# A change to a kernel

A Trainium2 kernel in raw Bass. Each change is traced through the code before it is run; then its result is given, and at the end why.

## The inputs

From the reference program:

~~~python
D_MODEL = 1024
BATCH = 1
SEQ = 2048
DEPTH = 1
DEC_BATCH = 8
DEC_SEQ = 1
PAST_LEN = 4096
PAGE_SIZE = 128
GLA_HEADS = 4
GLA_DV = D_MODEL // 2 // GLA_HEADS
GLA_DK = GLA_DV // 2
GLA_WIDTH = GLA_HEADS * GLA_DV
GLA_KWIDTH = GLA_HEADS * GLA_DK
GLA_RANK = 16
GLA_TAU = 16.0
GLA_CHUNK = 64
SWA_HEADS = 8
SWA_HD = 64
SWA_KV_HEADS = 2
SWA_GROUP = SWA_HEADS // SWA_KV_HEADS
SWA_WIDTH = SWA_HEADS * SWA_HD
SWA_KVWIDTH = SWA_KV_HEADS * SWA_HD
WINDOW = 128
MIX_WIDTH = GLA_WIDTH + SWA_WIDTH
EPS = 1e-6
NEG_INF = -1e30
SPLITS = (GLA_KWIDTH, GLA_KWIDTH, GLA_WIDTH, GLA_WIDTH, GLA_RANK,
          SWA_WIDTH, SWA_KVWIDTH, SWA_KVWIDTH, SWA_WIDTH)
IN_WIDTH = sum(SPLITS)
SPLIT_POINTS = [int(o) for o in np.cumsum(SPLITS)[:-1]]
kernel_name = "hymba_gla_swa_sink_step"
_drawn_inputs = setup_inputs
def setup_inputs(seed: int = 0) -> dict:
    key = jax.random.key(seed)
    ks = jax.random.split(key, 16)
    w_buf = min(WINDOW, PAST_LEN)
    f32 = jnp.float32
    return {
        "x_prompt": jax.random.normal(ks[0], (BATCH, SEQ, D_MODEL), f32),
        "x_sample": jax.random.normal(ks[1], (DEC_BATCH, DEC_SEQ, D_MODEL), f32),
        "state_gla": 0.5 * jax.random.normal(ks[2], (DEPTH, DEC_BATCH, GLA_HEADS, GLA_DK, GLA_DV), f32),
        "cache_win_k": jax.random.normal(ks[3], (DEPTH, DEC_BATCH, w_buf, SWA_KV_HEADS, SWA_HD), f32),
        "cache_win_v": jax.random.normal(ks[4], (DEPTH, DEC_BATCH, w_buf, SWA_KV_HEADS, SWA_HD), f32),
        "norm_in": 1.0 + 0.01 * jax.random.normal(ks[5], (DEPTH, D_MODEL), f32),
        "w_in": jax.random.normal(ks[6], (DEPTH, D_MODEL, IN_WIDTH), f32) * D_MODEL ** -0.5,
        "w_gate_up": jax.random.normal(ks[7], (DEPTH, GLA_RANK, GLA_KWIDTH), f32) * GLA_RANK ** -0.5,
        "b_gate": 0.1 * jax.random.normal(ks[8], (DEPTH, GLA_KWIDTH), f32),
        "gla_norm": 1.0 + 0.01 * jax.random.normal(ks[9], (DEPTH, GLA_DV), f32),
        "attn_sinks": 0.5 * jax.random.normal(ks[10], (DEPTH, SWA_HEADS), f32),
        "w_out": jax.random.normal(ks[11], (DEPTH, MIX_WIDTH, D_MODEL), f32) * MIX_WIDTH ** -0.5,
        "norm_f": 1.0 + 0.01 * jax.random.normal(ks[12], (D_MODEL,), f32),
    }
def setup_inputs(seed=0):
    import zlib
    import numpy as np
    out = dict(_drawn_inputs(seed))
    spreads = {}
    factors = {'norm_in': 3.645, 'gla_norm': 40.334, 'attn_sinks': 64.0, 'norm_f': 33.31}
    for name, (base, spread) in spreads.items():
        noise = np.random.default_rng([zlib.crc32(name.encode()), seed]).standard_normal(out[name].shape)
        drawn = base * np.exp(spread * noise) if base else spread * noise
        out[name] = __import__('jax').numpy.asarray(drawn.astype(out[name].dtype))
    for name, factor in factors.items():
        out[name] = (out[name] * factor).astype(out[name].dtype)
    return out
~~~

## The kernel

This version passes the check below. Parts that the changes do not touch are left out, as marked.

~~~python
from contextlib import ExitStack
import concourse.bass as bass
from concourse import mybir
F32 = mybir.dt.float32
F16 = mybir.dt.float16
BF16 = mybir.dt.bfloat16
I32 = mybir.dt.int32
ALU = mybir.AluOpType
ACT = mybir.ActivationFunctionType
AX = mybir.AxisListType
P = 128
D = 1024
DT = D // P
# ... lines 14 to 18 left out
HG, DK, DV = 4, 64, 128
FT = HG * DK // P
KVH, GRP, HD = 2, 4, 64
RANK = 16
GROUPS = [("gqk", 512), ("sq", 512), ("sklow", 272), ("gv", 512), ("gg", 512), ("sg", 512)]
COL = {}
_c = 0
for _name, _n in GROUPS:
    COL[_name] = _c
    _c += _n
IN_W = _c
OUT_GROUPS = 2
NG = len(GROUPS) + OUT_GROUPS
LEVELS = (64, 32, 16, 8)
LEAF = 8
LEAF_FLOOR = -20.0
U_SCALE = float(2 ** 10)
W_TOP = float(2 ** 15)
# ... lines 37 to 45 stand in the diff
class Tile:
    def __init__(self, off, j=None):
        self.off, self.j = off, j
        self.p = off % 2
    @property
    def n(self):
        return self.off if self.j is None else self.j * 2 + self.off
    def __add__(self, d):
        return Tile(self.off + d, self.j)
    @property
    def static(self):
        return self.j is None
    @property
    def tokens(self):
        return NS if self.static and self.off == NT else P
    @property
    def sample(self):
        return self.static and self.off == NT
class Events:
# ... lines 65 to 68 left out
    def wait(self, eng, name, t):
        if not (t.static and t.off < 0):
            eng.wait_ge(self.sem, self.at(name, t))
class Ring:
# ... lines 73 to 80 left out
    def _in_head(self, t):
        return t.static and t.off < 2
# ... lines 83 to 117 left out
def hymba_step_kernel(nc, xT_d, xq_d, xsT_d, xs_d, w_d, gin_d, gout_d, wgu_d, bg_d, sink_d, normf_d, normfT_d,
                      state_d, kcT_d, vc_d, sinks_s_d, ident_d, tri_d, lvl_d, leafscan_d, band_d, older_d, window_d,
                      y_d, ys_d, Sp_d, kp_d, vp_d, Ss_d, ksT_d, vs_d):
    with ExitStack() as ctx:
# ... lines 122 to 136 left out
        gv = sb("gla_v", [P, 2, HG * DV])
        sq = sb("win_q", [P, 2, GRP, P])
        kwin = sb("win_k", [P, 2, 2 * P])
        vwin = sb("win_v", [P, 2, 2, P])
        glow = sb("g_low", [P, 2, RANK])
        S_bd = sb("gla_state", [P, FT, 2, DV])
# ... lines 143 to 180 left out
        sink = sb("sinks", [P, 8])
        nsink = sb("neg_sinks", [P, 8])
# ... lines 183 to 185 left out
        inv = sb("inv_scale", [P, NG])
# ... lines 187 to 192 left out
        amax = sb("row_max", [P, 4])
# ... lines 194 to 210 left out
        w_lo_done = sem("w_lo_done")
        w_lo_pool = sem("w_lo_pool")
# ... lines 213 to 215 left out
        init = sem("init_done")
        pj = Ring(banks[0:2], sem("proj_full"), {"act": sem("proj_freed_act"), "dve": sem("proj_freed_dve")},
                  [("bc", "dve"), ("gqk", "act"), ("sq", "act"), ("sklow", "dve"), ("gv", "dve"),
                   ("gg", "act"), ("sg", "act")],
                  [("bc", "dve"), ("gqk", "act"), ("sq", "act"), ("sklow", "dve"), ("gv", "dve"), ("low", "act"),
# ... lines 221 to 223 left out
                  [("bc", 0), ("sklow", 0), ("bc", 1), ("gqk", 0), ("sklow", 1), ("gqk", 1), ("sq", 0), ("sq", 1),
                   ("gv", 0), ("gv", 1), ("gg", 0), ("sg", 0), ("gg", 1), ("sg", 1)])
# ... lines 226 to 243 left out
        dve_o = Events(sem("dve_out"), ["sg", "amw", "oms", "on0", "on1", "orstd", "gg", "am", "amc", "rsc", "gsc0",
# ... lines 245 to 250 left out
        smp = {"act": Events(sem("sample_act"), ["az", "ez", "l1", "a", "exp", "oln", "oexp", "hln", "hexp"]),
               "dve": Events(sem("sample_dve"), [
                   "mz", "km", "qz", "q2", "la", "kT", "qsz", "qs", "mx0", "mx", "nm", "esi", "sum", "den", "rden",
                   "pn", "sq", "n0", "n1", "rstd", "on", "gg", "am", "amc", "rsc", "rscs", "og", "hi", "lo",
# ... lines 255 to 290 left out
        def w_slice(g, w_in, w_out):
            if g < len(GROUPS):
                return w_in[:, :, COL[GROUPS[g][0]]:COL[GROUPS[g][0]] + GROUPS[g][1]]
            c = (g - len(GROUPS)) * D // OUT_GROUPS
            return w_out[:, :, c:c + D // OUT_GROUPS]
        def group_width(g):
            return GROUPS[g][1] if g < len(GROUPS) else D // OUT_GROUPS
        def staged(i):
            return stage[STAGE_OF[i]][:, 0:DT * group_width(PREP[i])].rearrange("p (d c) -> p d c", d=DT)
        def wait_staged(eng, i):
            eng.wait_ge(w_in_sem[STAGE_OF[i]], 16 * (STAGE_OF[:i].count(STAGE_OF[i]) + 1))
# ... lines 302 to 317 left out
        def _(sp):
            def load_x(t):
                n = t.tokens
                if not (t.static and t.off < 1):
# ... lines 322 to 327 left out
                if not (t.static and t.off < 1):
                    act_u.wait(sp, "ssq", t + -1)
                src = xs_d if t.sample else xq_d[bass.ds(t.n, 1)].rearrange("a p c -> (a p) c")
                sp.dma_start(xq[0:n, :], src).then_inc(xq_in, 16)
            def load_w(i):
                g = PREP[i]
                n = group_width(g)
                off = DT * (COL[GROUPS[g][0]] if g < len(GROUPS) else IN_W + (g - len(GROUPS)) * D // OUT_GROUPS)
                before = [b for b in range(i) if STAGE_OF[b] == STAGE_OF[i]]
                if before:
                    sp.wait_ge(w_hi_done, 2 * (before[-1] + 1))
                    sp.wait_ge(w_lo_done, before[-1] + 1)
                    sp.wait_ge(w_lo_pool, before[-1] + 1)
                sp.dma_start(staged(i).rearrange("p d c -> p (d c)"), w_d[:, off:off + DT * n]
                             ).then_inc(w_in_sem[STAGE_OF[i]], 16)
# ... lines 343 to 358 stand in the diff
            sp.wait_ge(w_hi_done, 2 * NG)
            def body(t):
                n = t.tokens
                if not (t.static and t.off == 0):
                    sp.wait_ge(y_out, t.n * 16)
                sp.dma_start(xres, xq_d[bass.ds(t.n, 1)].rearrange("a p c -> (a p) c")).then_inc(xres_in, 16)
                if not (t.static and t.off + 2 > NT):
                    load_x(t + 2)
                dve_o.wait(sp, "y", t)
                sp.dma_start(y_d[bass.ds(t.n, 1)].rearrange("a p c -> (a p) c"), xres).then_inc(y_out, 16)
            iterations(sp, body)
            t, s = Tile(NT - 1), Tile(NT)
            sp.wait_ge(y_out, t.n * 16)
            sp.dma_start(xres, xq_d[bass.ds(t.n, 1)].rearrange("a p c -> (a p) c")).then_inc(xres_in, 16)
# ... lines 373 to 379 left out
            for kv in range(KVH):
                sp.dma_start(kp_d[kv], kwin[HD * kv:HD * kv + HD, t.p, P:2 * P]).then_inc(tail_out, 16)
            sp.dma_start(vp_d, vwin[:, t.p, 1, :]).then_inc(tail_out, 16)
# ... lines 383 to 385 left out
            for h in range(HG):
                r, f = DK * (h % 2), h // 2
                sp.dma_start(Sp_d[h], S_bd[r:r + DK, f, h % 2, :]).then_inc(tail_out, 16)
# ... lines 389 to 400 left out
        def _(pe):
# ... lines 402 to 428 left out
            def proj_rest(t, name, d0, d1=DT):
                mm = rows(t, pj.bank(name, t), 0, COL[name], 512, d0, d1)
                if d1 == DT:
                    mm.then_inc(pj.full, 1)
            def bound(i):
                pe.wait_ge(w_row, i + 1)
                nc.tensor.matmul(accG[:, i:i + 1], ones[:, :].broadcast_to([P, P]), wcol[:, 0:1],
                                 start=True, stop=True).then_inc(w_bound, 1)
            def proj(t, name, d1=DT):
                if t.static and t.off <= 1:
                    i = PREP.index([g for g, _ in GROUPS].index(name))
                    pe.wait_ge(w_lo_done, i + 1)
                    pe.wait_ge(w_lo_pool, i + 1)
                pj.wait_free(pe, name, t)
                dve_u.wait(pe, "lo", t)
                bank = pj.bank(name, t)
                if name == "gqk":
                    mm = features(t, bank, 0, COL[name], 4)
                elif name == "sq":
                    mm = features(t, bank, 0, COL[name], 4)
                elif name == "gates":
                    mm = features(t, bank, 0, COL["gg"], DT, step=NS)
                elif name == "sklow":
                    features(t, bank, 0, COL[name], 1)
                    mm = rows(t, bank, P, COL[name] + P, P + RANK)
                else:
                    mm = rows(t, bank, 0, COL[name], 512, 0, d1)
                if d1 == DT:
                    mm.then_inc(pj.full, 1)
            def scores(t, pair):
                units = [f"s{2 * pair + h}" for h in range(KVH)]
                for name in units:
                    at_ring.wait_free(pe, name, t)
                if pair == 0:
                    pj.wait_freed(pe, "sq", t)
                    pj.wait_freed(pe, "sklow", t)
                    if not (t.static and t.off == 0):
                        win_kept.wait(pe, "win", t + -1)
                for i in range(2):
                    for h, name in enumerate(units):
                        r = h * HD
                        mm = nc.tensor.matmul(at_ring.bank(name, t)[:, i * 2 * P:(i + 1) * 2 * P],
                                              sq[r:r + HD, t.p, 2 * pair + i, :], kwin[r:r + HD, t.p, :],
                                              start=True, stop=True)
                        if i == 1:
                            mm.then_inc(at_ring.full, 1)
# ... lines 475 to 482 left out
            def values(t, u):
                if u == 0 and not (t.static and t.off == 0):
                    dve_o.wait(pe, "sg", t + -1)
                tr.wait_freed(pe, f"pt{u}", t)
                h = u % 2
                for i in range(2):
                    c = (u // 2 * 2 + i) * P + h * HD
                    for kb in range(2):
                        mm = nc.tensor.matmul(accS[:, c:c + HD], PT[:, u % 2, i, kb, :],
                                              vwin[:, t.p, kb, h * HD:h * HD + HD], start=kb == 0, stop=kb == 1)
                mm.then_inc(pe_pv.sem, 1)
            def turn_low(t):
                tr.wait_free(pe, "glT", t)
                pj.wait_freed(pe, "sklow", t)
                nc.tensor.transpose(tr.bank("glT", t)[0:RANK, 0:P], glow[:, t.p, :], ident[:, :]).then_inc(tr.full, 1)
            def gate_up(t):
                tr.wait_free(pe, "z", t)
                tr.wait_freed(pe, "glT", t)
                bank = tr.bank("z", t)
                for f in range(FT):
                    mm = nc.tensor.matmul(bank[:, f * P:f * P + P], wgu[:, f * P:f * P + P], glT[:, :],
                                          start=True, stop=True)
                mm.then_inc(tr.full, 1)
# ... lines 506 to 532 left out
            def gla_out(t):
                if not (t.static and t.off == 0):
                    dve_o.wait(pe, "gg", t + -1)
                    tr.wait_freed(pe, "SU", t + -1)
                at_ring.wait_freed(pe, "L2", t)
                pj.wait_freed(pe, "gv", t)
                for f in range(FT):
                    nc.tensor.matmul(accG[:, f * 2 * DV:(f + 1) * 2 * DV], EX[:, S_INTER, f, :],
                                     S_bd[:, f].rearrange("p h c -> p (h c)"), start=f == 0, stop=False,
                                     skip_group_check=True)
                for h in range(HG):
                    mm = nc.tensor.matmul(accG[:, h * DV:h * DV + DV], AT[:, h, :],
                                          gv[:, t.p, h * DV:h * DV + DV], start=False, stop=h == HG - 1,
                                          skip_group_check=True)
                mm.then_inc(pe_o.sem, 1)
            def state_update(t):
# ... lines 549 to 551 left out
                for h in range(HG):
                    r, f = DK * (h % 2), h // 2
                    mm = nc.tensor.matmul(bank[r:r + DK, f * DV:f * DV + DV], KST[:, h * DK:h * DK + DK],
                                          gv[:, t.p, h * DV:h * DV + DV], start=True, stop=True)
# ... lines 556 to 566 left out
            def out_proj(t, g):
# ... lines 568 to 570 left out
                if g == 0:
                    tr.wait_freed(pe, "og1", t)
                    if t.static and t.off == 0:
                        pe.wait_ge(w_lo_done, NG)
                        pe.wait_ge(w_lo_pool, NG)
# ... lines 576 to 606 left out
            def s_outer(r):
                bank = s_begin(f"kv{r}")
                after(pe, "dve_km")
                for b in range(2):
                    for h in range(HG):
                        c, o = (2 * b + h // 2) * DV, DK * (h % 2)
                        mm = nc.tensor.matmul(bank[o:o + DK, c:c + DV], s_km[:, 2 * r + b, h * DK:h * DK + DK],
                                              gv[0:NS, S.p, h * DV:h * DV + DV], start=True, stop=True)
# ... lines 615 to 640 left out
                after(pe, step)
                nc.tensor.matmul(bank[:, 0:src.shape[1]], ones[:, :].broadcast_to([P, P]), src, start=True, stop=True
                                 ).then_inc(pj.full, 1)
            def s_out_proj():
                bank = s_begin("y")
                after(pe, "dve_lo")
                for k in range(DT):
                    c = k * P
                    mm = split_product(bank[:, k * NS:k * NS + NS],
                                       [(wo_hi[:, f, c:c + P], wo_lo[:, f, c:c + P], s_ogh[:, f, :], s_ogl[:, f, :])
                                        for f in range(DT)])
                mm.then_inc(pj.full, 1)
            pe.wait_ge(ones_set, 1)
            bc(Tile(0))
# ... lines 655 to 690 stand in the diff
                scores(t, 1)
                values(t, 0)
                values(t, 1)
                if not early:
# ... lines 695 to 712 stand in the diff
                proj_rest(nxt, "sg", 5)
                out_proj(t, 0)
                if not (t.static and t.off + 2 > NT):
                    bc(t + 2)
                out_proj(t, 1)
            iterations(pe, body)
            t = Tile(NT - 1)
            turn_low(t)
            proj(S, "gqk")
            gate_up(t)
            scores(t, 0)
            proj(S, "sq")
            proj(S, "sklow")
            turn_probs(t, 0)
            turn_probs(t, 1)
            scores(t, 1)
            proj(S, "gv")
            s_turn_low()
            values(t, 0)
            proj(S, "gates")
# ... lines 733 to 762 left out
        def _(act):
            def square_rows(t):
                n, s = t.tokens, xst[0:t.tokens, t.p]
                act.wait_ge(xq_in, (t.n + 1) * 16)
                nc.scalar.activation(xq[0:n, :], xq[0:n, :], ACT.Square, accum_out=s[:, 0:1]).then_inc(act_u.sem, 1)
# ... lines 768 to 773 left out
            def split_u(t):
                n = t.tokens
                pj.wait_freed(act, "bc", t)
                if not (t.static and t.off < 2):
                    pj.wait_full(act, "sg", t + -2)
# ... lines 779 to 786 left out
            def take_sq(t):
                n = t.tokens
                pj.wait_full(act, "sq", t)
                bank = pj.bank("sq", t)[:, :].rearrange("p (f c) -> p f c", f=4)
                nc.scalar.activation(sq[:, t.p, :, 0:n], bank[:, :, 0:n], ACT.Identity,
                                     scale=invq[:, 1:2]).then_inc(pj.freed["act"], 1)
            def take_gate(t, g):
                n, name = t.tokens, ("gg", "sg")[g]
                pj.wait_full(act, name, t)
                if g == 0 and not (t.static and t.off == 0):
                    tr.wait_full(act, "og1", t + -1)
                nc.scalar.activation(gates[0:n, g * 512:g * 512 + 512], pj.bank(name, t)[0:n, :], ACT.Silu,
                                     scale=inv[0:n, 4 + g:5 + g]).then_inc(pj.freed["act"], 1)
            def take_low(t):
                tr.wait_full(act, "glT", t)
                nc.scalar.copy(glT[:, :], tr.bank("glT", t)[0:RANK, 0:P]).then_inc(tr.freed["act"], 1)
            def log_gate(t):
                tr.wait_freed(act, "z", t)
                nc.scalar.activation(EX[:, 1], EX[:, 0], ACT.Abs).then_inc(act_g.sem, 1)
                act_g.wait(act, "az", t)
                nc.scalar.activation(EX[:, 1], EX[:, 1], ACT.Exp, scale=-1.0).then_inc(act_g.sem, 1)
                act_g.wait(act, "ez", t)
                nc.scalar.activation(EX[:, 1], EX[:, 1], ACT.Ln, bias=1.0).then_inc(act_g.sem, 1)
            def decays(t):
                dve_g.wait(act, "scan", t)
                nc.scalar.activation(EX[:, S_INTER], bsum[:, :, :], ACT.Exp, scale=1 / TAU)
                nc.scalar.activation(dec[:, :].unsqueeze(2), bsum[:, :, P - 1:P], ACT.Exp, scale=1 / TAU)
                pool_g.wait(act, "leaf", t)
                nc.scalar.activation(EX[:, S_LEAFK], EX[:, S_LEAFQ], ACT.Exp, scale=-1 / TAU)
                nc.scalar.activation(EX[:, S_LEAFQ], EX[:, S_LEAFQ], ACT.Exp, scale=1 / TAU).then_inc(act_g.sem, 1)
                pool_g.wait(act, "D", t)
                dve_g.wait(act, "D", t)
                nc.scalar.activation(EX[:, 0:5], EX[:, 0:5], ACT.Exp, scale=1 / TAU).then_inc(act_g.sem, 1)
            def probs(t, u):
                at_ring.wait_freed(act, f"s{u}", t)
                for i in range(2):
                    k = head(u, i)
                    e = nc.scalar.activation(PR[:, u % 2, i, :], PR[:, u % 2, i, :], ACT.Exp, scale=-1.0,
                                             bias=wst[:, 0, k:k + 1], accum_out=wst[:, 1, k:k + 1])
                e.then_inc(act_w.sem, 1)
# ... lines 827 to 853 left out
                dve_o.wait(act, "hms", t)
                nc.scalar.activation(hst[0:n, 2:3], hst[0:n, 1:2], ACT.Ln).then_inc(act_o.sem, 1)
                act_o.wait(act, "hln", t)
                nc.scalar.activation(hst[0:n, 3:4], hst[0:n, 2:3], ACT.Exp, scale=-0.5).then_inc(act_o.sem, 1)
            def sum_w(i):
                wait_staged(act, i)
                if i >= 1:
                    act.wait_ge(w_abs_sum, i)
                src, n = staged(i), group_width(PREP[i])
                unread = (junk[:, 0:n], junk[:, 512:512 + n],
                          ogT_hi[:, 0:4].rearrange("p d c -> p (d c)").bitcast(BF16)[:, 0:n])
                for d in range(SUM_ROWS, DT):
                    a = nc.scalar.activation(unread[d - SUM_ROWS], src[:, d], ACT.Abs,
                                             accum_out=wabs[:, i % 2, d:d + 1])
# ... lines 868 to 876 stand in the diff
                    if d % 4 == 3:
                        h.then_inc(w_hi_done, 1)
            S = Tile(NT)
            def s_step(out, x, fn, **kw):
                nc.scalar.activation(out, x, fn, **kw).then_inc(smp["act"].sem, 1)
            def s_low():
                pj.wait_full(act, "low", S)
                nc.scalar.copy(glT[:, 0:NS], pj.bank("low", S)[0:RANK, 0:NS]).then_inc(pj.freed["act"], 1)
            def s_take_gates():
                pj.wait_full(act, "gates", S)
                bank = pj.bank("gates", S)[:, 0:DT * NS].rearrange("p (d b) -> p d b", d=DT)
                nc.scalar.activation(s_gates[:, 0:4], bank[:, 0:4], ACT.Silu, scale=inv[:, 4:5])
                nc.scalar.activation(s_gates[:, 4:8], bank[:, 4:8], ACT.Silu, scale=inv[:, 5:6]
                                     ).then_inc(pj.freed["act"], 1)
                nc.scalar.preload_act_table_set(LOG_EXP_SET)
# ... lines 892 to 904 left out
                nc.scalar.activation(s_p, s_p, ACT.Exp)
                s_step(s_st[:, 3, :], s_st[:, 2, :], ACT.Exp)
            def s_rsqrt(x, ln, out, ready, names):
                pj.wait_freed(act, ready, S)
                s_step(ln, x, ACT.Ln)
                after(act, f"act_{names[0]}")
                s_step(out, ln, ACT.Exp, scale=-0.5)
            for dst, src in ((ident[:, :], ident_d), (gin[:, :], gin_d)):
                act.dma_start(dst, src).then_inc(first_in, 16)
            nc.scalar.preload_act_table_set(LOG_EXP_SET)
            square_rows(Tile(0))
            norm_rows(Tile(0))
            sum_w(0)
# ... lines 918 to 939 stand in the diff
                if i == 3:
                    take_qk(Tile(1))
                if i == 4:
                    take_sq(Tile(0))
# ... lines 944 to 967 stand in the diff
                head_norm(t)
                take_out(t, 0)
                take_out(t, 1)
                if not (t.static and t.off + 2 > NT):
                    norm_rows(t + 2)
                take_gate(nxt, 0)
                take_gate(nxt, 1)
                nc.scalar.preload_act_table_set(LOG_EXP_SET)
                if not (t.static and t.off + 2 > NT):
                    split_u(t + 2)
                final_norm(t)
            iterations(act, body)
            t = Tile(NT - 1)
            take_low(t)
            take_qk(S)
            log_gate(t)
            probs(t, 0)
            probs(t, 1)
            take_sq(S)
            decays(t)
            probs(t, 2)
            probs(t, 3)
# ... lines 990 to 1003 left out
        def _(dve):
# ... lines 1005 to 1018 left out
            def norm_x(t):
# ... lines 1020 to 1022 left out
                if not (t.static and t.off == 0):
# ... lines 1024 to 1036 left out
            def take_kv(t):
# ... lines 1038 to 1043 left out
                else:
                    V.tensor_scalar(kwin[:, t.p, P:2 * P], bank[:, 0:P], inv[:, 2:3], None, ALU.mult)
                    V.tensor_scalar(vwin[:, t.p, 1, :], bank[:, P:2 * P], inv[:, 2:3], None, ALU.mult)
                V.tensor_scalar(glow[0:n, t.p, :], bank[0:n, 2 * P:2 * P + RANK], inv[0:n, 2:3], None,
                                ALU.mult).then_inc(pj.freed["dve"], 1)
            def take_gv(t):
                n = t.tokens
                pj.wait_full(dve, "gv", t)
                V.tensor_scalar(gv[0:n, t.p, :], pj.bank("gv", t)[0:n, :], inv[0:n, 3:4], None,
                                ALU.mult).then_inc(pj.freed["dve"], 1)
            def take_z(t):
                tr.wait_full(dve, "z", t)
                bank = tr.bank("z", t)
                for f in range(FT):
                    z = V.tensor_scalar(EX[:, 0, f, :], bank[:, f * P:f * P + P], bg[:, f:f + 1], None, ALU.add)
                z.then_inc(tr.freed["dve"], 1)
                tr.wait_freed(dve, "z", t)
                V.tensor_scalar(EX[:, 2], EX[:, 0], 0.0, None, ALU.min).then_inc(dve_g.sem, 1)
            def sums(t):
                act_g.wait(dve, "l1", t)
                dve_g.wait(dve, "mz", t)
                V.tensor_tensor(EX[:, 2], EX[:, 2], EX[:, 1], ALU.subtract).then_inc(dve_g.sem, 1)
                dve_g.wait(dve, "la", t)
                V.tensor_scalar(EX[:, 3], EX[:, 2], LEAF_FLOOR * TAU, None, ALU.max).then_inc(dve_g.sem, 1)
                dve_g.wait(dve, "lc", t)
                for f in range(FT):
                    V.tensor_tensor_scan(bsum[:, f, :], leafscan[:, 0, :], EX[:, 2, f, :], 0.0, ALU.mult, ALU.add)
                    sc = V.tensor_tensor_scan(lsum[:, f, :], leafscan[:, 1, :], EX[:, 3, f, :], 0.0, ALU.mult, ALU.add)
                sc.then_inc(dve_g.sem, 1)
                dve_g.wait(dve, "scan", t)
                for l in range(DVE_LEVELS):
                    level_differences(V, l)
                V.tensor_tensor(EX[:, S_STATE], bsum[:, :, P - 1:P].broadcast_to([P, FT, P]), bsum[:, :, :],
                                ALU.subtract).then_inc(dve_g.sem, 1)
# ... lines 1078 to 1097 left out
            def assemble_levels(t):
# ... lines 1099 to 1106 left out
                if not (t.static and t.off == 0):
                    pe_pv.wait(dve, "pv3", t + -1)
                V.tensor_copy(kwin[:, 1 - t.p, 0:P], kwin[:, t.p, P:2 * P])
                masked_copy(t, 2).then_inc(dve_g.sem, 1)
                dve_g.wait(dve, "L16", t)
                V.tensor_copy(vwin[:, 1 - t.p, 0, :], vwin[:, t.p, 1, :]).then_inc(win_kept.sem, 1)
# ... lines 1113 to 1122 left out
            def update_state(t):
                tr.wait_full(dve, "SU", t)
                bank = tr.bank("SU", t)
                for h in range(HG):
                    r, f = DK * (h % 2), h // 2
                    s = S_bd[r:r + DK, f, h % 2, :]
# ... lines 1129 to 1131 left out
            def row_max(t, u):
                at_ring.wait_full(dve, f"s{u}", t)
                if u >= 2:
                    tr.wait_full(dve, f"pt{u - 2}", t)
                elif not (t.static and t.off == 0):
                    tr.wait_full(dve, f"pt{u + 2}", t + -1)
                first = 1 if t.static and t.off == 0 else 0
                bank = at_ring.bank(f"s{u}", t)[:, :].rearrange("p (h c) -> p h c", h=2)
                V.tensor_copy(wst[:, 3, u:u + 1], nsink[:, u:u + 1])
                V.copy_predicated(bank[:, :, P:2 * P], bcast(older[:, :].bitcast(I32), 1, 2), bank[:, :, 0:P]
                                  ).then_inc(dve_w.sem, 1)
                dve_w.wait(dve, f"m{u}", t)
                V.tensor_copy(wst[:, 3, u:u + 1], nsink[:, u:u + 1])
                for i in range(2):
                    k = head(u, i)
                    m = V.tensor_tensor_reduce(PR[:, u % 2, i, :], bank[:, i, P:2 * P], band[:, first], -1.0,
                                               nsink[:, k:k + 1], ALU.add, ALU.min, wst[:, 0, k:k + 1])
                m.then_inc(at_ring.freed["dve"], 1)
            def take_pt(t, u):
# ... lines 1151 to 1153 left out
                elif not (t.static and t.off == 0):
# ... lines 1155 to 1158 left out
            def denominators(t):
                at_ring.wait_freed(dve, "s3", t)
                V.tensor_tensor(wst[:, 2, :], wst[:, 0, :], sink[:, :], ALU.add).then_inc(dve_w.sem, 1)
# ... lines 1162 to 1165 left out
            def gate_window(t):
# ... lines 1167 to 1171 left out
                dve_o.wait(dve, "sg", t)
# ... lines 1173 to 1178 left out
            def gate_gla(t):
# ... lines 1180 to 1183 left out
                pj.wait_freed(dve, "gg", t)
                for h in range(HG):
                    g = gates[0:n, h * DV:h * DV + DV]
                    gg = V.scalar_tensor_tensor(out=g, in0=accG[0:n, h * DV:h * DV + DV], scalar=o[:, 5, h:h + 1],
                                                in1=g, op0=ALU.mult, op1=ALU.mult)
                gg.then_inc(dve_o.sem, 1)
            def scale_rows(t):
                n = t.tokens
                a = amax[0:n]
                dve_o.wait(dve, "gg", t)
# ... lines 1194 to 1204 left out
                V.tensor_scalar(isc[0:n, :], inv[0:n, NG - 2:NG], a[:, 2:3], 1.0 / O_TOP, ALU.mult, ALU.mult
# ... lines 1206 to 1230 left out
            def w_gain(g):
                return (gin if g < len(GROUPS) else gout)[:, :]
            def row_bound(i):
# ... lines 1234 to 1241 left out
                V.tensor_tensor(wabs[:, s, :], wabs[:, s, :], w_gain(PREP[i]), ALU.mult).then_inc(w_dve, 1)
# ... lines 1243 to 1245 left out
            def scale_w(i):
                g = PREP[i]
# ... lines 1248 to 1252 left out
                c = 1.0 / U_SCALE if g < len(GROUPS) else 1.0
# ... lines 1254 to 1257 left out
                if i >= 2:
                    dve.wait_ge(w_lo_pool, i - 1)
                V.tensor_scalar(gs[:, i % 2, :], w_gain(g), wcol[:, 3:4], None, ALU.mult).then_inc(w_scaled, 1)
            def lo_w(i, half):
                dve.wait_ge(w_hi_done, 2 * i + half + 1)
                for d in (range(POOL_ROWS, 4), range(4, DT))[half]:
                    lo = V.scalar_tensor_tensor(out=w_slice(PREP[i], w_lo, wo_lo)[:, d], in0=staged(i)[:, d],
                                                scalar=gs[:, i % 2, d:d + 1],
                                                in1=w_slice(PREP[i], w_hi, wo_hi)[:, d],
                                                op0=ALU.mult, op1=ALU.subtract)
                if half:
                    lo.then_inc(w_lo_done, 1)
# ... lines 1270 to 1297 left out
            def s_window():
# ... lines 1299 to 1302 left out
                for h in range(KVH):
                    r = h * HD
                    q = V.tensor_copy(s_qs[r:r + HD, :, GRP * h:GRP * h + GRP],
                                      sq[r:r + HD, S.p, :, 0:NS].rearrange("p f b -> p b f"))
# ... lines 1307 to 1386 left out
            def s_residual():
# ... lines 1388 to 1394 left out
                for g in range(OUT_GROUPS):
                    k = slice(g * half, g * half + half)
                    s_done(V.scalar_tensor_tensor(out=s_y[:, k], in0=s_y[:, k],
                                                  scalar=inv[:, len(GROUPS) + g:len(GROUPS) + g + 1], in1=s_x[:, k],
                                                  op0=ALU.mult, op1=ALU.add))
                after(dve, "dve_h1")
                s_done(V.tensor_tensor(s_h2, s_y, s_y, ALU.mult))
                after(dve, "dve_hsq")
                s_done(V.tensor_reduce(s_hn[:, 0, :], s_h2.rearrange("p d b -> p b d"), AX.X, ALU.add))
                pj.wait_full(dve, "hs", S)
                s_freed(V.tensor_scalar(s_hn[:, 1, :], pj.bank("hs", S)[:, 0:NS], 1.0 / D, EPS, ALU.mult, ALU.add))
            def s_final_norm():
                after(dve, "act_hexp")
                rsqrt_step(smp["dve"], ["hn0", "hn1", "hr"], s_hn[:, 1, :], s_hn[:, 3, :], s_hn[:, 4, :],
                           s_hn[:, 5, :], Tile(0))
                s_done(V.tensor_tensor(s_y, s_y, bcast(s_hn[:, 5, :], 1, DT), ALU.mult))
# ... lines 1411 to 1416 stand in the diff
            scale_u(Tile(0))
            row_bound(0)
            split_u(Tile(0))
# ... lines 1420 to 1432 stand in the diff
                lo_w(i, 1)
                if i == 0:
                    mean_square(Tile(1))
                    norm_x(Tile(1))
                if i == 1:
                    split_u(Tile(1))
                if i == 2:
                    take_kv(Tile(1))
                if i + 2 < NG:
                    row_bound(i + 2)
# ... lines 1443 to 1458 stand in the diff
            V.memset(QE, 0.0).then_inc(init, 1)
# ... lines 1460 to 1470 stand in the diff
                row_max(t, 3)
                if early:
                    dve.wait_ge(init, 2)
                factors(t)
                take_pt(t, 2)
                if not early:
                    take_kv(nxt)
                take_pt(t, 3)
                assemble_leaves(t)
                denominators(t)
                assemble_levels(t)
                if not early:
                    take_gv(nxt)
                if not (t.static and t.off + 2 > NT):
# ... lines 1485 to 1492 left out
                if not (t.static and t.off + 2 > NT):
                    norm_x(t + 2)
                if not (t.static and t.off + 2 > NT):
# ... lines 1496 to 1501 left out
            take_z(t)
            row_max(t, 0)
            row_max(t, 1)
            sums(t)
# ... lines 1506 to 1508 left out
            row_max(t, 2)
            row_max(t, 3)
            take_gv(S)
# ... lines 1512 to 1546 left out
        def _(pool):
            G = nc.gpsimd
            def lo_w(i):
                pool.wait_ge(w_hi_done, 2 * i + 1)
                src = staged(i)
                for d in range(POOL_ROWS):
                    s = G.tensor_scalar(src[:, d], src[:, d], gs[:, i % 2, d:d + 1], None, ALU.mult)
                s.then_inc(w_in_place, 1)
                pool.wait_ge(w_in_place, i + 1)
                G.tensor_tensor(w_slice(PREP[i], w_lo, wo_lo)[:, 0:POOL_ROWS], src[:, 0:POOL_ROWS],
                                w_slice(PREP[i], w_hi, wo_hi)[:, 0:POOL_ROWS], ALU.subtract).then_inc(w_lo_pool, 1)
            def differences(t):
                dve_g.wait(pool, "scan", t)
                b = lsum[:, :, :].rearrange("p f (b c) -> p (f b) c", c=LEAF)
                G.tensor_tensor(EX[:, S_LEAFQ].rearrange("p f (b c) -> p (f b) c", c=LEAF), b,
                                b[:, :, LEAF // 2 - 1:LEAF // 2].broadcast_to([P, FT * P // LEAF, LEAF]),
                                ALU.subtract).then_inc(pool_g.sem, 1)
                for l in range(DVE_LEVELS, len(LEVELS)):
                    late = level_differences(G, l)
                late.then_inc(pool_g.sem, 1)
            def gates_over_sums(t):
                dve_w.wait(pool, "rden", t)
# ... lines 1569 to 1581 stand in the diff
            after(pool, "dve_am")
            G.partition_all_reduce(s_am[:, 1, :], s_am[:, 0, :], P, bass.bass_isa.ReduceOp.max
                                   ).then_inc(smp["pool"].sem, 1)
def _columns():
    import numpy as np
    heads = np.concatenate([np.arange(HD) + HD * (GRP * kv + f) for f in range(GRP) for kv in range(KVH)])
    gq, gk, gv, gg, low, sq, sk, sv, sg = np.split(
        np.arange(IN_W), np.cumsum([256, 256, 512, 512, 16, 512, 128, 128]))
    return [np.concatenate([gq, gk]), sq[heads], np.concatenate([sk, sv, low]), gv, gg, sg[heads]], heads
def kernel(**inputs):
    import numpy as np
    import ml_dtypes
    import concourse.bacc as _bacc
    from concourse.bass_utils import run_bass_kernel_spmd as _run
# ... lines 1596 to 1617 left out
    arrays = {
# ... lines 1619 to 1627 left out
        "sink": np.broadcast_to(a["attn_sinks"][0][head_of], (P, 8)),
# ... lines 1629 to 1663 left out
~~~

## The check

Each version is built for the chip and then run in the instruction-level simulator with its race detector on. The run must end, and the outputs must be finite and agree with the reference within bounds. A version can fail by a data race, a semaphore race, a deadlock, NaN or inf, wrong values, a read of memory that it has not written, or a refusal by the build. The simulator fills memory that was never written with NaN and refuses most reads of bytes that still belong to an earlier tile.

## Change 1, to the kernel above

~~~diff
--- before.py
+++ after.py
@@ -37,9 +37,8 @@
 O_TOP = float(2 ** 14)
 LOG_EXP_SET = "natural_log_exp_and_others"
 PREP = [2, 0, 1, 3, 4, 5, 6, 7]
-STAGE_OF = [0, 1, 2, 3, 0, 2, 1, 0]
-LOAD_ORDER = [0, 1, 2, 3, 4, 6, 5, 7]
-POOL_ROWS = 2
+STAGE_OF = [2, 3, 1, 0, 2, 3, 1, 0]
+POOL_ROWS = 3
 SUM_ROWS = 5
 DVE_LEVELS = 2
 S_LEVEL, S_STATE, S_LEAFK, S_INTER, S_LEAFQ = 0, 4, 5, 6, 7
@@ -343,16 +342,16 @@
             load_x(Tile(0))
             load_w(0)
             load_w(1)
+            load_w(2)
             load_x(Tile(1))
-            for i in LOAD_ORDER[2:4]:
-                load_w(i)
+            load_w(3)
             for dst, src in ((gout[:, :], gout_d), (wgu[:, :], wgu_d), (bg[:, :], bg_d), (sink[:, :], sink_d), (normf[:, :], normf_d),
                              (leafmask[:, :], tri_d), (lvlmask[:, :, :], lvl_d), (leafscan[:, :, :], leafscan_d),
                              (band[:, :, :], band_d), (older[:, :], older_d),
                              (window[:, :, :], window_d), (s_sink[:, 0:1], sinks_s_d),
                              (normfT[:, :], normfT_d)):
                 sp.dma_start(dst, src).then_inc(const_in, 16)
-            for i in LOAD_ORDER[4:]:
+            for i in range(4, NG):
                 load_w(i)
             sp.wait_ge(w_lo_done, NG)
             sp.wait_ge(w_lo_pool, NG)
@@ -655,36 +654,33 @@
             bound(0)
             bound(1)
             proj(Tile(0), "sklow")
+            bound(2)
             bc(Tile(1))
-            bound(2)
             proj(Tile(0), "gqk")
             bound(3)
             proj(Tile(1), "sklow")
             proj(Tile(1), "gqk")
+            proj(Tile(0), "sq")
             bound(4)
-            proj(Tile(0), "sq")
             proj(Tile(1), "sq")
+            proj(Tile(0), "gv")
             bound(5)
-            proj(Tile(0), "gv")
+            proj(Tile(1), "gv")
+            pe.wait_ge(init, 1)
+            turn_low(Tile(0))
             bound(6)
-            proj(Tile(1), "gv")
+            proj(Tile(0), "gg")
             bound(7)
-            pe.wait_ge(init, 1)
+            proj(Tile(0), "sg")
             def body(t):
                 nxt = t + 1
                 early = t.static and t.off == 0
-                turn_low(t)
-                if early:
-                    proj(t, "gg")
-                    scores(t, 0)
-                    gate_up(t)
-                else:
+                if not early:
+                    turn_low(t)
                     proj(nxt, "gqk")
-                    gate_up(t)
-                    scores(t, 0)
-                if early:
-                    proj(t, "sg")
-                else:
+                gate_up(t)
+                scores(t, 0)
+                if not early:
                     proj(nxt, "sq")
                 turn_probs(t, 0)
                 turn_probs(t, 1)
@@ -695,18 +691,26 @@
                     proj(nxt, "sklow")
                 turn_probs(t, 2)
                 turn_probs(t, 3)
+                if early:
+                    proj(nxt, "gg", 3)
                 leaf_scores(t)
-                if not early:
+                if early:
+                    proj_rest(nxt, "gg", 3, 6)
+                else:
                     proj(nxt, "gv")
                 values(t, 2)
                 level_scores(t, "L1", 0)
                 values(t, 3)
                 level_scores(t, "L2", 2)
                 turn_keys(t)
-                proj(nxt, "gg", 3)
+                if early:
+                    proj_rest(nxt, "gg", 6)
+                else:
+                    proj(nxt, "gg", 3)
                 gla_out(t)
                 state_update(t)
-                proj_rest(nxt, "gg", 3)
+                if not early:
+                    proj_rest(nxt, "gg", 3)
                 proj(nxt, "sg", 5)
                 turn_out(t, 0)
                 turn_out(t, 1)
@@ -868,9 +872,9 @@
                 a.then_inc(w_abs_sum, 1)
             def hi_w(i):
                 act.wait_ge(w_scaled, i + 1)
-                if PREP[i] >= len(GROUPS):
-                    act.wait_ge(w_lo_done, len(GROUPS))
-                    act.wait_ge(w_lo_pool, len(GROUPS))
+                if i == len(GROUPS):
+                    act.wait_ge(w_lo_done, i - 1)
+                    act.wait_ge(w_lo_pool, i - 1)
                 src, hi = staged(i), w_slice(PREP[i], w_hi, wo_hi)
                 for d in range(DT):
                     h = nc.scalar.activation(hi[:, d], src[:, d], ACT.Identity, scale=gs[:, i % 2, d:d + 1])
@@ -918,22 +922,15 @@
             split_u(Tile(0))
             sum_w(1)
             for i in range(NG):
-                if i == NG - 1:
-                    take_low(Tile(0))
-                    act.wait_ge(w_lo_pool, i)
-                    log_gate(Tile(0))
-                    probs(Tile(0), 0)
-                    probs(Tile(0), 1)
                 if i == 5:
                     take_sq(Tile(1))
                 hi_w(i)
-                if i == 0:
-                    square_rows(Tile(1))
                 if i == 1:
                     split_u(Tile(1))
                 if i + 2 < NG:
                     sum_w(i + 2)
                 if i == 0:
+                    square_rows(Tile(1))
                     norm_rows(Tile(1))
                 if i == 2:
                     take_qk(Tile(0))
@@ -944,24 +941,24 @@
             def body(t):
                 nxt = t + 1
                 early = t.static and t.off == 0
+                take_low(t)
                 if not early:
-                    take_low(t)
                     take_qk(nxt)
-                    log_gate(t)
-                    probs(t, 0)
-                    probs(t, 1)
-                    take_sq(nxt)
-                decays(t)
+                log_gate(t)
+                probs(t, 0)
+                probs(t, 1)
                 if early:
                     act.wait_ge(w_lo_done, NG)
                     act.wait_ge(w_lo_pool, NG)
+                    take_gate(t, 0)
+                    take_gate(t, 1)
+                    nc.scalar.preload_act_table_set(LOG_EXP_SET)
+                else:
+                    take_sq(nxt)
+                decays(t)
                 probs(t, 2)
                 probs(t, 3)
                 sink_term(t)
-                if early:
-                    take_gate(t, 0)
-                    take_gate(t, 1)
-                    nc.scalar.preload_act_table_set(LOG_EXP_SET)
                 take_kst(t)
                 if not (t.static and t.off + 2 > NT):
                     square_rows(t + 2)
@@ -1411,6 +1408,9 @@
                 after(dve, "dve_hn")
                 s_done(V.tensor_tensor(s_y, s_y, bcast(normfT[:, :], 2, NS), ALU.mult))
             V.memset(ones[:, :], 1.0).then_inc(ones_set, 1)
+            V.memset(kwin[:, 0, 0:P], 0.0)
+            V.memset(vwin[:, 0, 0, :], 0.0)
+            V.memset(S_bd[:, :, :, :], 0.0)
             dve.wait_ge(first_in, 16 * 2)
             mean_square(Tile(0))
             norm_x(Tile(0))
@@ -1420,13 +1420,6 @@
             scale_w(0)
             row_bound(1)
             for i in range(NG):
-                if i == NG - 1:
-                    dve.wait_ge(w_lo_done, i)
-                    dve.wait_ge(w_lo_pool, i)
-                    take_z(Tile(0))
-                    row_max(Tile(0), 0)
-                    row_max(Tile(0), 1)
-                    sums(Tile(0))
                 lo_w(i, 0)
                 if i + 1 < NG:
                     scale_w(i + 1)
@@ -1443,16 +1436,13 @@
                 if i == 0:
                     take_kv(Tile(0))
                     scale_u(Tile(1))
-                if i == 1:
+                if i == 3:
                     dve.wait_ge(const_in, 16 * 13)
                     V.tensor_scalar(s_sink[:, 1:2], s_sink[:, 0:1], -1.0, None, ALU.mult)
-                    V.tensor_scalar(nsink[:, :], sink[:, :], -1.0, None, ALU.mult)
-                    V.memset(kwin[:, 0, 0:P], 0.0)
-                    V.memset(vwin[:, 0, 0, :], 0.0)
-                    V.memset(S_bd[:, :, :, :], 0.0).then_inc(init, 1)
+                    V.tensor_scalar(nsink[:, :], sink[:, :], -1.0, None, ALU.mult).then_inc(init, 1)
+                if i == 4:
+                    take_gv(Tile(0))
                 if i == 5:
-                    take_gv(Tile(0))
-                if i == 6:
                     take_gv(Tile(1))
             dve.wait_ge(w_lo_done, NG)
             dve.wait_ge(w_lo_pool, NG)
@@ -1460,11 +1450,10 @@
             def body(t):
                 nxt = t + 1
                 early = t.static and t.off == 0
-                if not early:
-                    take_z(t)
-                    row_max(t, 0)
-                    row_max(t, 1)
-                    sums(t)
+                take_z(t)
+                row_max(t, 0)
+                row_max(t, 1)
+                sums(t)
                 take_pt(t, 0)
                 take_pt(t, 1)
                 row_max(t, 2)
@@ -1569,13 +1558,10 @@
                 pj.wait_freed(pool, "sg", t)
                 g = gates[:, 512:1024].rearrange("p (h c) -> p h c", h=8)
                 G.tensor_tensor(g, g, bcast(wst[:, 5, :], 2, HD), ALU.mult).then_inc(pool_w.sem, 1)
-            for i in range(NG - 1):
+            for i in range(NG):
                 lo_w(i)
-            differences(Tile(0))
-            lo_w(NG - 1)
             def body(t):
-                if not (t.static and t.off == 0):
-                    differences(t)
+                differences(t)
                 gates_over_sums(t)
             iterations(pool, body)
             body(Tile(NT - 1))
~~~

### Trace

1. Hunks in order.
- Constants: STAGE_OF becomes [2,3,1,0,2,3,1,0], LOAD_ORDER goes, POOL_ROWS 2→3.
- SP: loads 0, 1, 2, x(1), 3, constants, then 4..7.
- PE prologue: bound(2) ahead of bc(1), sq0 ahead of bound(4), gv0 ahead of bound(5). The init wait moves up within it; turn_low(0), gg0 and sg0 enter the prologue.
- PE body: those steps leave the early tile, and gg(1) is cut 0–3, 3–6, 6–8.
- hi_w: the wait is at i==6 only, for 5.
- ACT prologue loses the tile-0 softmax work; square_rows(1) follows sum_w(2). ACT body does it instead, with take_gate ahead of decays.
- DVE: memsets of kwin, vwin and S_bd at the start, nsink and init at i==3, take_gv at i==4 and i==5, take_z/row_max/sums in body.
- Pool: eight lo_w, then differences in body.

2. Staging slots. Slot 2 has i=0,4; slot 3 has 1,5; slot 1 has 2,6; slot 0 has 3,7. load_w(4) finds before=[0] and waits w_hi_done 2, w_lo_done 1, w_lo_pool 1. load_w(7) waits 8, 4, 4. The first four loads have no wait of their own. wait_staged(0) asks 16 and wait_staged(4) asks 32 on w_in_sem[2], with load 5 on w_in_sem[3]. Can load 4's increments satisfy the wait for load 0? No: load 4 is issued only after load 0's readers finish. Each staging semaphore has one DMA in flight, as the Trainium skill's DMA page advises.

3. Row split. Pool writes rows 0,1,2, and DVE half 0 covers `range(POOL_ROWS, 4)` = row 3, half 1 rows 4..7. Every row is written once. Pool waits `w_hi_done, 2 * i + 1`, which ACT gives after d=3, so rows 0..2 were read before Pool scales them in place. The ALU operands are SBUF only, legal for Pool.

4. The PE projection ring has two banks. The printed head order is bc0, sklow0, bc1, gqk0, sklow1, gqk1, sq0, sq1, gv0, gv1, gg0, sg0, gg1, sg1. The new PE order gives exactly that. ACT frees gqk0, gqk1 (i=2,3), sq0 (i=4), sq1 (start of i=5), gg0, sg0. DVE frees bc0, sklow0, bc1, sklow1, gv0 (i=4), gv1 (i=5). Counts therefore agree with the printed order.

5. Can the prologue cycle through w_bound? DVE trip i runs lo_w(i,0), scale_w(i+1), lo_w(i,1), then row_bound(i+2). scale_w(k) consumes bound(k), so bound(k) must not need w_lo_done k.
- bound(2) follows sklow0, needing lo 1.
- bound(3) follows gqk0, needing lo 2.
- bound(4) follows sq0, needing lo 3, plus gqk0 freed at ACT i=2 and sklow1 freed at DVE i=2.
- bound(5) follows gv0, needing lo 4, plus sq0 freed at ACT i=4 after hi_w(4); that needs w_scaled 5, given in DVE trip 3.
- bound(6) follows gv1, init and turn_low. sq1 is freed before hi_w(5), and init comes in DVE trip 3.
- bound(7) follows gg0, needing lo 5 and gv0 freed in DVE trip 4.
No edge points back. sg0 then needs lo 6 and gv1 freed in trip 5, while nothing in the DVE loop needs sg0.

6. bound(2) ahead of bc(1): bound(2) waits `w_row, i + 1` = 3, given by row_bound(2), which follows mean_square(1) and norm_x(1) in DVE trip 0. If norm_x(1) consumed bc(1), this would be a cycle. The body of norm_x is left out. The printed calls separate norm_x from scale_u, and scale_u(Tile(1)) comes after row_bound(2), which fits norm_x preparing the operand of bc and scale_u consuming its bank. The printed lines show no cycle, but this place is not fully closed.

7. accG reuse in PSUM. Does bound(k+1) write while DVE reads column k? row_bound(k+1), which raises w_row, comes after scale_w(k) in DVE trip k-1, and bound(k+1) waits for it. The bank has one user at a time.

8. hi_w(6) now waits for w_lo_done 5 and w_lo_pool 5. Is wo_hi placed over a slot whose last reader is group 5? The allocation is left out. wo_hi and wo_lo would be 16 KiB per partition each as 8x1024 two-byte values, the size of one 8x512 fp32 slot. The old wait of 6 fits slot 2, last used by i=5; the new wait of 5 fits slot 2, last used by i=4. If wo_lo lies on slot 3 (last i=5), row d of wo_lo is 2048 bytes, the same bytes as fp32 row d. Pool's rows 0..2 and DVE's rows 3..7 then stay with the engine that last used them, and each engine passes a wait of its own in between (Pool on `w_in_place` 7, DVE on `w_dve` in row_bound(7)); ACT's reads of i=5 precede w_hi_done 13. hi_w(7) follows hi_w(6) on ACT. Consistent, though it rests on an unseen placement.

9. Zeroed memory and constants. The memsets of kwin, vwin and S_bd precede the nsink instruction carrying init on the same DVE queue, which the Trainium skill's TensorE page calls strict FIFO; PE waits `init, 1` before any scores or gla_out. take_kv(0) writes other columns, P:2P. The constants number 13, matching `16 * 13`. gout's first use is row_bound(6) in trip 4, after the wait in trip 3. wgu, read by gate_up, is covered through init. nsink is first read by row_max in body.

10. Early body. DVE passes w_lo_done NG and w_lo_pool NG before take_z and row_max, so EX and PR are written only after all slots are finished. ACT log_gate waits for z to be freed, and probs waits for row_max; both inherit this. take_gate(0,·) follows ACT's own NG waits. Pool starts differences after its last lo_w and a wait on "scan". The removed NG-1 waits leave with the work they protected.

11. Does the early body stall? take_low(0) needs only turn_low(0), already issued. gate_up needs glT freed. probs 0 and 1 feed turn_probs. take_gate(0,0) finds gg0 full and take_gate(0,1) finds sg0 full, both issued before body. Neither waits for later PE work. The table preload for log/exp comes before decays, so Exp runs there under the log/exp set. Event order on act_g (az, ez, l1, then decays) and on act_w is unchanged.

12. gg(1) in pieces: proj(nxt,"gg",3) does d 0..2 without an increment, proj_rest 3..6 gives none, and proj_rest 6..8 raises pj.full once. proj waits for gg0 freed. No other matmul uses that ring bank before sg1, which takes the other bank. All eight terms are summed once. On later tiles the old two-piece form stays.

13. ACT trip 0: square_rows(1) after sum_w(2). sum_w(2) needs load 2, which is now ahead of load_x(1) and waits for nothing; x(1) waits for ssq of tile 0, done before the loop. DVE's mean_square(1) only waits longer.

14. Weighing: no certain fault was found. The riskiest new access is hi_w(6) writing wo_hi after only five groups. The lines `act.wait_ge(w_lo_done, i - 1)` and `act.wait_ge(w_lo_pool, i - 1)` together with slot 2's last use at i=4 cover it if wo_hi shares that slot. Next comes bound(2) before bc(1), kept from a cycle by scale_u(Tile(1)) standing after row_bound(2). The forecast is a pass, with a race or a deadlock as the remaining risks.

Verdict before the run: it passes the check (chance of passing: 79 in 100).

### Result

The version passed the check.

## Why change 1 passed

A near version deadlocked:

~~~text
DeadlockException: Deadlock detected!
simulate(): machine quiescent with 20 timeline(s) still parked — deadlock:
  core 0 I-4316: parked on SemWait { wait: SyncWait { sync_type: semaphore, id: 113, ant_name: Some("w_scale_done"), wait_mode: sem_ge_imm, wait_value: Some(7), wait_reg: None }, receive_overhead_ns: 4 }
  core 0 I-5140: parked on SemWait { wait: SyncWait { sync_type: semaphore, id: 112, ant_name: Some("w_bound_done"), wait_mode: sem_ge_imm, wait_value: Some(7), wait_reg: None }, receive_overhead_ns: 7 }
[cut]
~~~

From that version to this one:

~~~diff
--- before.py
+++ after.py
@@ -669,8 +669,8 @@
             pe.wait_ge(init, 1)
             turn_low(Tile(0))
+            bound(6)
             proj(Tile(0), "gg")
-            bound(6)
+            bound(7)
             proj(Tile(0), "sg")
-            bound(7)
             def body(t):
                 nxt = t + 1
@@ -1441,7 +1441,7 @@
                     V.tensor_scalar(s_sink[:, 1:2], s_sink[:, 0:1], -1.0, None, ALU.mult)
                     V.tensor_scalar(nsink[:, :], sink[:, :], -1.0, None, ALU.mult).then_inc(init, 1)
+                if i == 4:
+                    take_gv(Tile(0))
                 if i == 5:
-                    take_gv(Tile(0))
-                if i == 6:
                     take_gv(Tile(1))
             dve.wait_ge(w_lo_done, NG)
~~~

The closest point is the weight-preparation loop against the two-bank projection ring. In ring order `("gg", 0)` reuses the bank of `("gv", 0)`, so `proj(Tile(0), "gg")` waits for `take_gv(Tile(0))`.

In the near version that call stood at i == 5, after `scale_w(6)` in the same DVE trip. `scale_w(6)` needs `bound(6)`, which stood behind `proj(Tile(0), "gg")` on PE. That closes a cycle. The message fits: one wait on `w_bound_done` for 7, likely `scale_w(6)` on DVE, and one on `w_scale_done` for 7, which is `act.wait_ge(w_scaled, i + 1)` in `hi_w(6)`. The engines are not named, so the pairing is likely.

Here `bound(6)` precedes gg0, and gv0 is freed in trip 4. gg0 needs `w_lo_done` 5, also from trip 4, while `bound(7)` is needed only by `scale_w(7)` in trip 6. sg0 comes after `bound(7)`, and gv1 is freed in trip 5. By the printed lines either edit alone would break this cycle; not run. The deciding rule comes from the code: an engine executes its waits in program order, so a bound may not stand behind a projection whose bank is freed only after that bound is used.

On a chip. No chip run of this version is shown, and a pass in the simulator leaves that open.

The trace in hindsight. The forecast was right. Step 5 decided it: it put each bound against the lo count and bank release before it, and its last entry, gg0 needing lo 5 and gv0 freed in trip 4, is the edge that closed the cycle in the near version, where gv0 was freed only in trip 5 and `bound(6)` stood behind gg0. 

Step 14 ranked `hi_w(6)` and `bound(2)` as riskiest and passed over this edge. Step 6 rested on the left-out body of norm_x; the pass settles that doubt for the simulator. Step 8 guessed where wo_hi and wo_lo lie; the pass shows no race there in the simulator, but not the placement.

To carry over. When projections move into a weight-preparation loop on a two-bank ring, check for each bound that every projection ahead of it on PE gets its bank and weights from DVE, ACT and Pool steps that come before that bound is consumed.
